# A change to a kernel

A Trainium2 kernel in Tile. Each change is traced through the code before it is run; then its result is given, and at the end why.

## The inputs

From the reference program:

~~~python
D_MODEL = 2048
BATCH = 1
SEQ = 512
DEPTH = 1
N_MIXERS = 2
GRID_W = 64
NA_HEADS = 16
NA_HEAD_DIM = D_MODEL // NA_HEADS
WIN_H = 8
WIN_W = 16
ML_PROJ_FACTOR = 2
ML_INNER = ML_PROJ_FACTOR * D_MODEL
ML_HEADS = 4
ML_HEAD_DIM = ML_INNER // ML_HEADS
ML_QKV_BLOCK = 4
ML_CONV_K = 4
ML_CHUNK = 64
MLP_HIDDEN = 4 * D_MODEL
RMS_EPS = 1e-6
LN_EPS = 1e-5
kernel_name = 'hybrid_natten_mlstm_encoder'
_drawn_inputs = setup_inputs
def setup_inputs(seed: int = 0) -> dict:
    key = jax.random.key(seed)
    ks = iter(jax.random.split(key, 32))
    nrm = lambda shape, s: jax.random.normal(next(ks), shape, jnp.float32) * s
    n_a = (DEPTH + N_MIXERS - 1) // N_MIXERS
    n_m = DEPTH // N_MIXERS
    D, I, NH = D_MODEL, ML_INNER, ML_HEADS
    f_bias = jnp.tile(jnp.linspace(3.0, 6.0, NH, dtype=jnp.float32), 2)
    return {
        'x': nrm((BATCH, SEQ, D), 1.0),
        'norm_mix': 1.0 + nrm((DEPTH, D), 0.02),
        'norm_mlp': 1.0 + nrm((DEPTH, D), 0.02),
        'na_w_qkv': nrm((n_a, D, 3 * D), D ** -0.5),
        'na_q_gain': 1.0 + nrm((n_a, NA_HEAD_DIM), 0.02),
        'na_k_gain': 1.0 + nrm((n_a, NA_HEAD_DIM), 0.02),
        'na_rel_bias': nrm((n_a, NA_HEADS, 2 * WIN_H - 1, 2 * WIN_W - 1), 0.1),
        'na_w_o': nrm((n_a, D, D), D ** -0.5),
        'ml_w_up': nrm((n_m, D, 2 * I), D ** -0.5),
        'ml_conv_w': nrm((n_m, ML_CONV_K, I), ML_CONV_K ** -0.5),
        'ml_conv_b': nrm((n_m, I), 0.02),
        'ml_w_q': nrm((n_m, I // ML_QKV_BLOCK, ML_QKV_BLOCK, ML_QKV_BLOCK), ML_QKV_BLOCK ** -0.5),
        'ml_w_k': nrm((n_m, I // ML_QKV_BLOCK, ML_QKV_BLOCK, ML_QKV_BLOCK), ML_QKV_BLOCK ** -0.5),
        'ml_w_v': nrm((n_m, I // ML_QKV_BLOCK, ML_QKV_BLOCK, ML_QKV_BLOCK), ML_QKV_BLOCK ** -0.5),
        'ml_w_ig': nrm((n_m, 3 * I, 2 * NH), (3 * I) ** -0.5),
        'ml_b_ig': nrm((n_m, 2 * NH), 0.1),
        'ml_w_fg': nrm((n_m, 3 * I, 2 * NH), (3 * I) ** -0.5),
        'ml_b_fg': f_bias[None, :] + nrm((n_m, 2 * NH), 0.1),
        'ml_out_norm': 1.0 + nrm((n_m, I), 0.02),
        'ml_skip': 1.0 + nrm((n_m, I), 0.02),
        'ml_w_down': nrm((n_m, I, D), I ** -0.5),
        'mlp_w1': nrm((DEPTH, D, MLP_HIDDEN), D ** -0.5),
        'mlp_w2': nrm((DEPTH, MLP_HIDDEN, D), MLP_HIDDEN ** -0.5),
    }
def setup_inputs(seed=0):
    import zlib
    import numpy as np
    out = dict(_drawn_inputs(seed))
    spreads = {}
    factors = {'norm_mix': 8.0,
     'norm_mlp': 8.889,
     'na_q_gain': 8.0,
     'na_k_gain': 8.0,
     'na_rel_bias': 3.809}
    for name, (base, spread) in spreads.items():
        noise = np.random.default_rng([zlib.crc32(name.encode()), seed]).standard_normal(out[name].shape)
        drawn = base * np.exp(spread * noise) if base else spread * noise
        out[name] = __import__('jax').numpy.asarray(drawn.astype(out[name].dtype))
    for name, factor in factors.items():
        out[name] = (out[name] * factor).astype(out[name].dtype)
    return out
~~~

## The kernel

This version passes the check below.

~~~python
from contextlib import ExitStack
import numpy as np
import concourse.bass as bass
import concourse.tile as tile
from concourse import mybir
from concourse.masks import make_identity
from concourse._compat import with_exitstack
F32 = mybir.dt.float32
F32R = mybir.dt.float32r
AF = mybir.ActivationFunctionType
ALU = mybir.AluOpType
AX = mybir.AxisListType
P = 128
T = 512
D = 2048
KT = D // P
ROWS, COLS = 8, 64
HEADS = 16
WIN_W = 16
HID = 8192
NCH = HID // D
QB = 4
NG = D // T
EPS = 1e-6
SCALE = float(P) ** -0.5
NEG = -3.0e38
KEYS = ((0, 3), (0, 1), (1, 2), (2, 3))
REACH = ((0, 1), (1, 2), (2, 3), (3, 0))
SPAN = ((0, 192, 64), (64, 320, 0), (192, 448, 0), (320, 512, 0))
class Unit:
    def __init__(self, name, src, act, done, kind):
        self.name, self.src, self.act, self.done, self.kind = name, src, act, done, kind
        self.n = KT // 4 if kind == "narrow" else KT
        self.raw, self.parts, self.ps = {}, {}, None
        self.load, self.before, self.after, self.lag = None, None, None, 0
@with_exitstack
def natten_mlp_kernel(ctx, tc, x_t, gains, w_qkv, bias, w_o, w1, w2, out_t):
    nc = tc.nc
    const = ctx.enter_context(tc.tile_pool(name="const", bufs=1))
    act = ctx.enter_context(tc.tile_pool(name="act", bufs=KT))
    res = ctx.enter_context(tc.tile_pool(name="res", bufs=KT))
    work = ctx.enter_context(tc.tile_pool(name="work", bufs=32))
    raw = ctx.enter_context(tc.tile_pool(name="raw", bufs=5))
    hl = ctx.enter_context(tc.tile_pool(name="hl", bufs=4))
    small = ctx.enter_context(tc.tile_pool(name="small", bufs=8))
    psum = ctx.enter_context(tc.tile_pool(name="psum", bufs=8, space=bass.MemoryType.PSUM))
    def wtile(name, dt=F32):
        return work.tile([P, T], dt, tag="w", name=name)
    def bank(name):
        return psum.tile([P, T], F32, tag="b", name=name)
    def ttile(name):
        return small.tile([P, T], F32, tag="t", name=name, bufs=2)
    def pair(in_act, name):
        if in_act:
            return (act.tile([P, T], F32R, tag="h", name=f"{name}h"), act.tile([P, T], F32R, tag="l", name=f"{name}l"))
        return wtile(f"{name}h", F32R), wtile(f"{name}l", F32R)
    def split(src, name, in_act=False, gain=None):
        h, l = pair(in_act, name)
        if gain is None:
            nc.scalar.activation(h, src, AF.Copy)
            nc.vector.tensor_tensor(out=l, in0=src, in1=h.bitcast(F32), op=ALU.subtract)
        else:
            nc.scalar.activation(h, src, AF.Copy, scale=gain)
            nc.vector.scalar_tensor_tensor(out=l, in0=src, scalar=gain, in1=h.bitcast(F32),
                                           op0=ALU.mult, op1=ALU.subtract)
        return h, l
    gain = const.tile([P, 2 * KT + 2], F32, name="gain")
    nc.scalar.dma_start(out=gain, in_=gains)
    g_mix, g_mlp = gain[:, :KT], gain[:, KT:2 * KT]
    g_q, g_k = gain[:, 2 * KT:2 * KT + 1], gain[:, 2 * KT + 1:]
    nc.scalar.preload_act_table_set("natural_log_exp_and_others")
    ident = const.tile([P, P], F32, name="ident")
    make_identity(nc, ident)
    ones_r = {}
    for n in (P, D):
        tmp = ttile(f"ones_{n}")
        nc.vector.memset(tmp[:, :P], 1.0 / n)
        ones_r[n] = const.tile([P, P], F32R, name=f"ones_r_{n}")
        nc.vector.tensor_copy(out=ones_r[n], in_=tmp[:, :P])
    eps = const.tile([P, 1], F32, name="eps")
    nc.vector.memset(eps, EPS)
    side = []
    pos = [0]
    def later(lag, fn):
        side.append((pos[0] + lag, fn))
    def run_side(until):
        while True:
            due = sorted((s for s in side if s[0] <= until), key=lambda s: s[0])
            if not due:
                return
            for s in due:
                side.remove(s)
                s[1]()
    def load_raw(u, i):
        if i % 2:
            return
        t = raw.tile([P, 2, T], F32, tag="raw", name=f"w_{u.name}_{i}")
        if u.load is not None and i == 0:
            for m in range(2):
                u.load(m)
                nc.sync.dma_start(out=t[:, m], in_=u.src[m * P:(m + 1) * P])
        elif u.kind != "narrow":
            nc.sync.dma_start(out=t, in_=u.src[i * P:(i + 2) * P].rearrange("(k p) n -> p k n", p=P))
        else:
            nc.sync.dma_start(out=t.rearrange("p a (k n) -> p (a k) n", n=P),
                              in_=u.src[i * T:(i + 2) * T].rearrange("(k p) n -> p k n", p=P))
        if u.load is not None and i:
            u.load(i)
            u.load(i + 1)
        u.raw[i], u.raw[i + 1] = t[:, 0], t[:, 1]
    def split_raw(u, i):
        h = hl.tile([P, T], F32R, tag="wh", name=f"wh_{u.name}_{i}")
        l = hl.tile([P, T], F32R, tag="wl", name=f"wl_{u.name}_{i}")
        s = u.raw.pop(i)
        nc.scalar.activation(h, s, AF.Copy)
        nc.vector.tensor_tensor(out=l, in0=s, in1=h.bitcast(F32), op=ALU.subtract)
        u.parts[i] = (h, l)
    def multiply(u, i):
        if u.ps is None:
            u.ps = [bank(f"mm_{u.name}_{j}") for j in range(1 if u.kind == "narrow" else 4)]
        wh, wl = u.parts.pop(i)
        for n in range(4):
            c = slice(n * P, (n + 1) * P)
            k, ps = (4 * i + n, u.ps[0]) if u.kind == "narrow" else (i, u.ps[n])
            ah, al = u.act[k]
            if u.kind == "tokens":
                ops = ((ah[:, c], wh), (ah[:, c], wl), (al[:, c], wh))
            else:
                ops = ((wh[:, c], ah), (wh[:, c], al), (wl[:, c], ah))
            for m, (a, b) in enumerate(ops):
                nc.tensor.matmul(out=ps, lhsT=a, rhs=b, start=(k == 0 and m == 0), stop=(k == KT - 1 and m == 2))
    def run(chunks):
        AHEAD, LOAD = 3, 9
        loaded = prepared = 0
        for n, (u, i) in enumerate(chunks):
            while loaded < min(n + LOAD + 1, len(chunks)):
                load_raw(*chunks[loaded])
                loaded += 1
            if u.before is not None:
                u.before(i)
            while prepared < min(n + AHEAD + 1, len(chunks)):
                split_raw(*chunks[prepared])
                prepared += 1
            multiply(u, i)
            pos[0] += 1
            if u.after is not None:
                u.after(i)
            if i == u.n - 1 and u.lag:
                later(u.lag, lambda u=u: u.done(u.ps))
            elif i == u.n - 1:
                u.done(u.ps)
            run_side(pos[0])
    rstd = const.tile([P, T], F32, name="rstd")
    def inverse_rms(sq, n, name, then, lag=2, in_act=False):
        sh, sl = split(sq, f"{name}s", in_act)
        def finish():
            ms = bank(f"ms_{name}")
            nc.tensor.matmul(out=ms, lhsT=ones_r[n], rhs=sh, start=True, stop=False)
            nc.tensor.matmul(out=ms, lhsT=ones_r[n], rhs=sl, start=False, stop=True)
            if in_act:
                y, r = (act.tile([P, T], F32, tag=t, name=f"{name}{t}") for t in "hl")
            else:
                y, r = wtile(f"{name}y"), wtile(f"{name}n")
            nc.scalar.activation(y, ms, AF.Ln, bias=eps)
            nc.scalar.activation(y, y, AF.Exp, scale=-0.5)
            nc.vector.scalar_tensor_tensor(out=r, in0=y, scalar=-0.5, in1=y, op0=ALU.mult, op1=ALU.mult)
            nc.vector.scalar_tensor_tensor(out=r, in0=ms, scalar=eps, in1=r, op0=ALU.add, op1=ALU.mult)
            nc.vector.scalar_tensor_tensor(out=r, in0=r, scalar=1.5, in1=y, op0=ALU.add, op1=ALU.mult)
            then(y, r)
        later(lag, finish)
    xa, xt = [], {}
    sq_sum = const.tile([P, T], F32, name="sq_sum")
    r_mix = const.tile([P, QB], F32, name="r_mix")
    def load_x(k):
        xt[k] = wtile(f"x_{k}")
        nc.sync.dma_start(out=xt[k], in_=x_t[k * P:(k + 1) * P])
    def enter_x(k):
        xa.append(split(xt[k], f"x{k}", in_act=True, gain=g_mix[:, k:k + 1]))
    def add_square(k, total, src, sq):
        nc.scalar.activation(sq if k else total, src, AF.Square)
        if k:
            nc.gpsimd.tensor_tensor(out=total, in0=total, in1=sq, op=ALU.add)
    def keep_rstd(y, r):
        nc.scalar.activation(rstd, r, AF.Copy)
        ps = bank("r_mix")
        for j in range(QB):
            nc.tensor.transpose(out=ps[:, j * P:(j + 1) * P], in_=r[:, j * P:(j + 1) * P], identity=ident)
        nc.vector.tensor_copy(out=r_mix, in_=ps[:, ::P])
    oa = [None] * HEADS
    heads_out = []
    vs = {}
    bts = {}
    def enter_heads(h0, h1):
        for h in range(h0, h1):
            oa[h] = split(heads_out[h], f"oa_{h}", in_act=True)
    def load_bias(h):
        if h < HEADS:
            bts[h] = wtile(f"bt_{h}")
            nc.sync.dma_start(out=bts[h], in_=bias[h])
    def v_done(g):
        def done(ps):
            vs[g] = [split(ps[j], f"v{g}_{j}", gain=r_mix[:, j:j + 1]) for j in range(QB)]
        return done
    class Head:
        def __init__(self, h):
            self.h = h
            self.p = {}
        def normed(self, which, gain, then=None):
            def done(ps):
                name = f"{which}{self.h}"
                q = wtile(f"{name}r")
                nc.vector.tensor_tensor(out=q, in0=ps[0], in1=rstd, op=ALU.mult)
                sq = wtile(f"{name}s")
                nc.scalar.activation(sq, q, AF.Square)
                def norm(y, r):
                    cut = 64 if which == "q" else 0
                    for dst, src in ((slice(cut, T), slice(0, T - cut)), (slice(0, cut), slice(T - cut, T))):
                        if src.start < T:
                            nc.vector.scalar_tensor_tensor(out=y[:, dst], in0=q[:, src], scalar=gain, in1=r[:, src],
                                                           op0=ALU.mult, op1=ALU.mult)
                    setattr(self, which, split(y, name))
                inverse_rms(sq, P, name, norm)
                if then is not None:
                    then()
            return done
        def attend(self):
            load_bias(self.h + 1)
            later(3, lambda: self.scores(0))
            later(4, lambda: self.scores(1))
            later(6, self.transposed)
            later(8, self.mix)
        def scores(self, n):
            h = self.h
            s = bank(f"s_{h}_{n}")
            for i in range(2):
                b = 2 * n + i
                q = [z[:, b * P:(b + 1) * P] for z in self.q]
                if b == 0:
                    k = [z.rearrange("p (n m) -> p n m", m=P)[:, 0::3, :] for z in self.k]
                else:
                    k = [z[:, (b - 1) * P:(b + 1) * P] for z in self.k]
                o = s[:, i * 256:(i + 1) * 256]
                nc.tensor.matmul(out=o, lhsT=q[0], rhs=k[0], start=True, stop=False)
                nc.tensor.matmul(out=o, lhsT=q[0], rhs=k[1], start=False, stop=False)
                nc.tensor.matmul(out=o, lhsT=q[1], rhs=k[0], start=False, stop=True)
            t = wtile(f"t_{h}_{n}")
            halves = [t[:, i * 256:(i + 1) * 256] for i in range(2)]
            if n == 0:
                nc.vector.scalar_tensor_tensor(out=t, in0=s, scalar=SCALE, in1=bts[h], op0=ALU.mult, op1=ALU.add)
            else:
                bt = bts.pop(h)
                for i in range(2):
                    nc.vector.scalar_tensor_tensor(out=halves[i], in0=s[:, i * 256:(i + 1) * 256], scalar=SCALE,
                                                   in1=bt[:, 256:], op0=ALU.mult, op1=ALU.add)
            st = small.tile([P, 6], F32, tag="st", name=f"st_{h}_{n}")
            nc.vector.tensor_reduce(out=st[:, 0:2], in_=t.rearrange("p (b k) -> p b k", b=2), axis=AX.X, op=ALU.max,
                                    negate=True)
            for i in range(2):
                nc.scalar.activation(halves[i], halves[i], AF.Exp, bias=st[:, i:i + 1], accum_out=st[:, 2 + i:3 + i])
            nc.vector.reciprocal(out=st[:, 4:6], in_=st[:, 2:4])
            for i in range(2):
                nc.vector.tensor_scalar(out=halves[i], in0=halves[i], scalar1=st[:, 4 + i:5 + i], scalar2=None,
                                        op0=ALU.mult)
                self.p[2 * n + i] = halves[i]
        def transposed(self):
            h, p = self.h, self.p
            self.pt = []
            for n in range(2):
                ps = bank(f"pt_{h}_{n}")
                for i in range(2):
                    tile_ = 2 * n + i
                    for m, b in enumerate(REACH[tile_]):
                        key = KEYS[b].index(tile_) * P
                        nc.tensor.transpose(out=ps[:, (2 * i + m) * P:(2 * i + m + 1) * P], in_=p[b][:, key:key + P],
                                            identity=ident)
                ph, pl = split(ps, f"p{h}_{n}")
                self.pt += [(ph[:, :256], pl[:, :256]), (ph[:, 256:], pl[:, 256:])]
        def mix(self):
            h = self.h
            o = bank(f"o_{h}")
            c = slice((h % 4) * P, (h % 4 + 1) * P)
            for n, (ph, pl) in enumerate(self.pt):
                vh, vl = (z[:, c] for z in vs[h // 4][n])
                q0, q1, off = SPAN[n]
                ph, pl, dst = ph[:, off:off + q1 - q0], pl[:, off:off + q1 - q0], o[:, q0:q1]
                for m, (a, b) in enumerate(((vh, ph), (vh, pl), (vl, ph))):
                    nc.tensor.matmul(out=dst, lhsT=a, rhs=b, start=(n + m == 0), stop=(n == 3 and m == 2),
                                     skip_group_check=True)
            r = res.tile([P, T], F32, tag="r", name=f"at_{h}")
            nc.scalar.activation(r, o, AF.Copy)
            heads_out.append(r)
            if h == HEADS - 1:
                enter_heads(h, HEADS)
    units = []
    for g in range(NG):
        u = Unit(f"v{g}", w_qkv[:, 2 * D + g * T:2 * D + (g + 1) * T], xa, v_done(g), "tokens")
        units.append(u)
        for h in range(4 * g, 4 * g + 4):
            hd = Head(h)
            units.append(Unit(f"q{h}", w_qkv[:, h * P:(h + 1) * P], xa, hd.normed("q", g_q), "narrow"))
            units.append(Unit(f"k{h}", w_qkv[:, D + h * P:D + (h + 1) * P], xa, hd.normed("k", g_k, hd.attend), "narrow"))
    def enter_ahead(i):
        for k in ((0, 1) if i == 0 else (i + 1,) if i + 1 < KT else ()):
            enter_x(k)
        if i == KT // 2:
            load_bias(0)
    def squares(i):
        add_square(i, sq_sum, xt[i], xt[i])
        if i == KT - 1:
            inverse_rms(sq_sum, D, "x", keep_rstd, lag=1)
    units[0].after = squares
    units[0].load, units[0].lag = load_x, 2
    units[0].before = enter_ahead
    units[-1].after = lambda i: later(1, lambda: enter_heads(4 * i, min(4 * i + 4, HEADS - 1)))
    acc, xb = [], []
    def load_residual(g):
        def before(i):
            if i == 0:
                for f in range(4 * g, 4 * g + 4):
                    acc.append(res.tile([P, T], F32, tag="r", name=f"acc_{f}"))
                    nc.sync.dma_start(out=acc[f], in_=x_t[f * P:(f + 1) * P])
        return before
    def o_done(g):
        def done(ps):
            for f in range(4 * g, 4 * g + 4):
                nc.vector.tensor_tensor(out=acc[f], in0=ps[f % 4], in1=acc[f], op=ALU.add)
                xb.append(split(acc[f], f"a{f}", gain=g_mlp[:, f:f + 1]))
                add_square(f, sq_sum, acc[f], ttile(f"asq_{f}") if f else None)
            if g == NG - 1:
                inverse_rms(sq_sum, D, "a", keep_rstd2, lag=3, in_act=True)
        return done
    def keep_rstd2(y, r):
        nc.scalar.activation(rstd, r, AF.Copy)
    for g in range(NG):
        u = Unit(f"o{g}", w_o[:, g * T:(g + 1) * T], oa, o_done(g), "wide")
        u.before = load_residual(g)
        units.append(u)
    ha = {}
    def h_done(c):
        def done(ps):
            for s in ps:
                z = ttile(f"z_{c}_{len(ha[c])}")
                nc.vector.scalar_tensor_tensor(out=z, in0=s, scalar=0.0, in1=rstd, op0=ALU.max, op1=ALU.mult)
                nc.scalar.activation(z, z, AF.Square)
                ha[c].append(split(z, f"ha_{c}_{len(ha[c])}", in_act=True))
        return done
    def y_done(c, f0):
        def done(ps):
            for f, s in enumerate(ps, f0):
                nc.vector.tensor_tensor(out=acc[f], in0=acc[f], in1=s, op=ALU.add)
                if c == NCH - 1:
                    nc.sync.dma_start(out=out_t[f * P:(f + 1) * P], in_=acc[f])
        return done
    for c in range(NCH):
        ha[c] = []
        for g in range(NG):
            col = c * D + g * T
            units.append(Unit(f"h{c}_{g}", w1[:, col:col + T], xb, h_done(c), "wide"))
        rows = slice(c * D, (c + 1) * D)
        for g in range(NG):
            if c == NCH - 1 and g == NG - 1:
                for f in range(4 * g, 4 * g + 4):
                    units.append(Unit(f"y{c}_{g}_{f}", w2[rows, f * P:(f + 1) * P], ha[c], y_done(c, f), "narrow"))
            else:
                units.append(Unit(f"y{c}_{g}", w2[rows, g * T:(g + 1) * T], ha[c], y_done(c, 4 * g), "wide"))
    run([(u, i) for u in units for i in range(u.n)])
    run_side(1 << 30)
def kernel(**inputs):
    import concourse.bacc as bacc
    from concourse.bass_utils import run_bass_kernel_spmd
    a = {k: np.asarray(v) for k, v in inputs.items()}
    rb = a["na_rel_bias"][0]
    bias = np.full((HEADS, P, 2 * 2 * P), NEG, np.float32)
    r = np.arange(ROWS)[:, None, None]
    i = np.arange(ROWS)[None, None, :]
    u = np.arange(WIN_W)[None, :, None]
    for cl in range(WIN_W):
        rows = slice(cl * ROWS, (cl + 1) * ROWS)
        first, off = (u - cl + 7, P) if cl < 8 else (u - (cl - 8) + 15, 0)
        bias[:, rows, off:off + P] = rb[:, i - r + 7 + 0 * u, first + 0 * (i + r)].reshape(HEADS, ROWS, P)
        off = 2 * P + cl * ROWS
        bias[:, rows, off:off + P] = rb[:, i - r + 7 + 0 * u, u + 7 + 0 * (i + r)].reshape(HEADS, ROWS, P)
    ins = {
        "x_t": a["x"].reshape(ROWS, COLS, D).transpose(2, 1, 0).reshape(D, T),
        "gains": np.concatenate([a["norm_mix"].reshape(KT, P), a["norm_mlp"].reshape(KT, P),
                                 a["na_q_gain"].reshape(1, P), a["na_k_gain"].reshape(1, P)]).T,
        "w_qkv": a["na_w_qkv"][0],
        "bias": bias,
        "w_o": a["na_w_o"][0],
        "w1": a["mlp_w1"][0],
        "w2": a["mlp_w2"][0],
    }
    nc = bacc.Bacc("TRN2", target_bir_lowering=False, num_devices=1)
    arrays, args = {}, []
    for name, v in ins.items():
        v = np.ascontiguousarray(v)
        arrays[f"in_{name}"] = v
        args.append(nc.dram_tensor(f"in_{name}", v.shape, mybir.dt.from_np(v.dtype), kind="ExternalInput").ap())
    out = nc.dram_tensor("out_0", (D, T), F32, kind="ExternalOutput").ap()
    with tile.TileContext(nc) as tc:
        natten_mlp_kernel(tc, *args, out)
    res = run_bass_kernel_spmd(nc, [arrays], core_ids=[0])
    y = res.results[0]["out_0"].reshape(D, COLS, ROWS).transpose(2, 1, 0)
    return np.ascontiguousarray(y).reshape(a["x"].shape)
~~~

## The check

Each version is built for the chip and then run in the instruction-level simulator with its race detector on. The run must end, and the outputs must be finite and agree with the reference within bounds. A version can fail by a data race, a semaphore race, a deadlock, NaN or inf, wrong values, a read of memory that it has not written, or a refusal by the build. The simulator fills memory that was never written with NaN and refuses most reads of bytes that still belong to an earlier tile. Tile gives a tile its slot at its first write; tiles of one tag take their slots in the order in which the code first writes them, while other ready work may be reordered; a deadlock over slots is found when the kernel is built.

## Change 1, to the kernel above

~~~diff
--- before.py
+++ after.py
@@ -25,6 +25,7 @@
 SCALE = float(P) ** -0.5
 NEG = -3.0e38
 KEYS = ((0, 3), (0, 1), (1, 2), (2, 3))
+STEP, WAIT, PAIR, LAST = 1, 3, 2, 15
 REACH = ((0, 1), (1, 2), (2, 3), (3, 0))
 SPAN = ((0, 192, 64), (64, 320, 0), (192, 448, 0), (320, 512, 0))
 class Unit:
@@ -54,13 +55,22 @@
         if in_act:
             return (act.tile([P, T], F32R, tag="h", name=f"{name}h"), act.tile([P, T], F32R, tag="l", name=f"{name}l"))
         return wtile(f"{name}h", F32R), wtile(f"{name}l", F32R)
-    def split(src, name, in_act=False, gain=None):
+    def split(*args, **kwargs):
+        steps = split_steps(*args, **kwargs)
+        while True:
+            try:
+                next(steps)
+            except StopIteration as end:
+                return end.value
+    def split_steps(src, name, in_act=False, gain=None):
         h, l = pair(in_act, name)
         if gain is None:
             nc.scalar.activation(h, src, AF.Copy)
+            yield STEP
             nc.vector.tensor_tensor(out=l, in0=src, in1=h.bitcast(F32), op=ALU.subtract)
         else:
             nc.scalar.activation(h, src, AF.Copy, scale=gain)
+            yield STEP
             nc.vector.scalar_tensor_tensor(out=l, in0=src, scalar=gain, in1=h.bitcast(F32),
                                            op0=ALU.mult, op1=ALU.subtract)
         return h, l
@@ -83,6 +93,10 @@
     pos = [0]
     def later(lag, fn):
         side.append((pos[0] + lag, fn))
+    def start(steps):
+        wait = next(steps, None)
+        if wait is not None:
+            later(wait, lambda: start(steps))
     def run_side(until):
         while True:
             due = sorted((s for s in side if s[0] <= until), key=lambda s: s[0])
@@ -112,9 +126,10 @@
         h = hl.tile([P, T], F32R, tag="wh", name=f"wh_{u.name}_{i}")
         l = hl.tile([P, T], F32R, tag="wl", name=f"wl_{u.name}_{i}")
         s = u.raw.pop(i)
+        u.parts[i] = (h, l)
         nc.scalar.activation(h, s, AF.Copy)
+        yield 2 * STEP
         nc.vector.tensor_tensor(out=l, in0=s, in1=h.bitcast(F32), op=ALU.subtract)
-        u.parts[i] = (h, l)
     def multiply(u, i):
         if u.ps is None:
             u.ps = [bank(f"mm_{u.name}_{j}") for j in range(1 if u.kind == "narrow" else 4)]
@@ -129,6 +144,9 @@
                 ops = ((wh[:, c], ah), (wh[:, c], al), (wl[:, c], ah))
             for m, (a, b) in enumerate(ops):
                 nc.tensor.matmul(out=ps, lhsT=a, rhs=b, start=(k == 0 and m == 0), stop=(k == KT - 1 and m == 2))
+            pos[0] += 1
+            if n < 3:
+                run_side(pos[0])
     def run(chunks):
         AHEAD, LOAD = 3, 9
         loaded = prepared = 0
@@ -139,10 +157,9 @@
             if u.before is not None:
                 u.before(i)
             while prepared < min(n + AHEAD + 1, len(chunks)):
-                split_raw(*chunks[prepared])
+                start(split_raw(*chunks[prepared]))
                 prepared += 1
             multiply(u, i)
-            pos[0] += 1
             if u.after is not None:
                 u.after(i)
             if i == u.n - 1 and u.lag:
@@ -151,23 +168,33 @@
                 u.done(u.ps)
             run_side(pos[0])
     rstd = const.tile([P, T], F32, name="rstd")
-    def inverse_rms(sq, n, name, then, lag=2, in_act=False):
-        sh, sl = split(sq, f"{name}s", in_act)
-        def finish():
-            ms = bank(f"ms_{name}")
-            nc.tensor.matmul(out=ms, lhsT=ones_r[n], rhs=sh, start=True, stop=False)
-            nc.tensor.matmul(out=ms, lhsT=ones_r[n], rhs=sl, start=False, stop=True)
-            if in_act:
-                y, r = (act.tile([P, T], F32, tag=t, name=f"{name}{t}") for t in "hl")
-            else:
-                y, r = wtile(f"{name}y"), wtile(f"{name}n")
-            nc.scalar.activation(y, ms, AF.Ln, bias=eps)
-            nc.scalar.activation(y, y, AF.Exp, scale=-0.5)
-            nc.vector.scalar_tensor_tensor(out=r, in0=y, scalar=-0.5, in1=y, op0=ALU.mult, op1=ALU.mult)
-            nc.vector.scalar_tensor_tensor(out=r, in0=ms, scalar=eps, in1=r, op0=ALU.add, op1=ALU.mult)
-            nc.vector.scalar_tensor_tensor(out=r, in0=r, scalar=1.5, in1=y, op0=ALU.add, op1=ALU.mult)
-            then(y, r)
-        later(lag, finish)
+    def inverse_rms(sq, n, name, new):
+        half = P // 2
+        t = ttile(f"{name}t")
+        nc.scalar.activation(t[:half], sq[half:], AF.Copy)
+        yield STEP
+        nc.vector.tensor_tensor(out=t[:half], in0=t[:half], in1=sq[:half], op=ALU.add)
+        yield STEP
+        parts = new(f"{name}s", F32R)
+        nc.scalar.activation(parts[:half], t[:half], AF.Copy)
+        yield STEP
+        nc.vector.tensor_tensor(out=parts[half:], in0=t[:half], in1=parts[:half].bitcast(F32), op=ALU.subtract)
+        yield WAIT
+        ms = bank(f"ms_{name}")
+        nc.tensor.matmul(out=ms, lhsT=ones_r[n], rhs=parts, start=True, stop=True)
+        yield STEP
+        y, r = new(f"{name}y", F32), new(f"{name}n", F32)
+        nc.scalar.activation(y, ms, AF.Ln, bias=eps)
+        yield STEP
+        nc.scalar.activation(y, y, AF.Exp, scale=-0.5)
+        yield STEP
+        nc.scalar.activation(r, y, AF.Square, scale=0.5 ** 0.5)
+        yield STEP
+        nc.vector.scalar_tensor_tensor(out=r, in0=ms, scalar=eps, in1=r, op0=ALU.add, op1=ALU.mult)
+        yield STEP
+        nc.vector.scalar_tensor_tensor(out=r, in0=r, scalar=-1.5, in1=y, op0=ALU.add, op1=ALU.mult)
+        yield STEP
+        return r, y
     xa, xt = [], {}
     sq_sum = const.tile([P, T], F32, name="sq_sum")
     r_mix = const.tile([P, QB], F32, name="r_mix")
@@ -180,11 +207,12 @@
         nc.scalar.activation(sq if k else total, src, AF.Square)
         if k:
             nc.gpsimd.tensor_tensor(out=total, in0=total, in1=sq, op=ALU.add)
-    def keep_rstd(y, r):
-        nc.scalar.activation(rstd, r, AF.Copy)
+    def norm_x():
+        r, _ = yield from inverse_rms(sq_sum, D, "x", wtile)
+        nc.scalar.activation(rstd, r, AF.Copy, scale=-1.0)
         ps = bank("r_mix")
         for j in range(QB):
-            nc.tensor.transpose(out=ps[:, j * P:(j + 1) * P], in_=r[:, j * P:(j + 1) * P], identity=ident)
+            nc.tensor.transpose(out=ps[:, j * P:(j + 1) * P], in_=rstd[:, j * P:(j + 1) * P], identity=ident)
         nc.vector.tensor_copy(out=r_mix, in_=ps[:, ::P])
     oa = [None] * HEADS
     heads_out = []
@@ -205,30 +233,62 @@
         def __init__(self, h):
             self.h = h
             self.p = {}
-        def normed(self, which, gain, then=None):
-            def done(ps):
-                name = f"{which}{self.h}"
-                q = wtile(f"{name}r")
-                nc.vector.tensor_tensor(out=q, in0=ps[0], in1=rstd, op=ALU.mult)
-                sq = wtile(f"{name}s")
-                nc.scalar.activation(sq, q, AF.Square)
-                def norm(y, r):
-                    cut = 64 if which == "q" else 0
-                    for dst, src in ((slice(cut, T), slice(0, T - cut)), (slice(0, cut), slice(T - cut, T))):
-                        if src.start < T:
-                            nc.vector.scalar_tensor_tensor(out=y[:, dst], in0=q[:, src], scalar=gain, in1=r[:, src],
-                                                           op0=ALU.mult, op1=ALU.mult)
-                    setattr(self, which, split(y, name))
-                inverse_rms(sq, P, name, norm)
-                if then is not None:
-                    then()
-            return done
-        def attend(self):
-            load_bias(self.h + 1)
-            later(3, lambda: self.scores(0))
-            later(4, lambda: self.scores(1))
-            later(6, self.transposed)
-            later(8, self.mix)
+        def normed(self, which, gain, ps):
+            name = f"{which}{self.h}"
+            q = wtile(f"{name}r")
+            nc.vector.tensor_tensor(out=q, in0=ps[0], in1=rstd, op=ALU.mult)
+            yield STEP
+            sq = ttile(f"{name}q")
+            nc.scalar.activation(sq, q, AF.Square)
+            yield STEP
+            r, y = yield from inverse_rms(sq, P, name, wtile)
+            cut = 64 if which == "q" else 0
+            for dst, src in ((slice(cut, T), slice(0, T - cut)), (slice(0, cut), slice(T - cut, T))):
+                if src.start < T:
+                    nc.vector.scalar_tensor_tensor(out=y[:, dst], in0=q[:, src], scalar=gain, in1=r[:, src],
+                                                   op0=ALU.mult, op1=ALU.mult)
+            yield STEP
+            return (yield from split_steps(y, name))
+        def query(self, ps):
+            self.q = yield from self.normed("q", g_q, ps)
+        def attend(self, ps):
+            h = self.h
+            load_bias(h + 1)
+            self.k = yield from self.normed("k", g_k, ps)
+            yield WAIT
+            start(self.scores(0))
+            yield PAIR
+            yield from self.scores(1)
+            yield WAIT
+            pt = []
+            for n in range(2):
+                ps = bank(f"pt_{h}_{n}")
+                for i, tile_ in enumerate((2 * n, 2 * n + 1)):
+                    for m, b in enumerate(REACH[tile_]):
+                        key = KEYS[b].index(tile_) * P
+                        nc.tensor.transpose(out=ps[:, (2 * i + m) * P:(2 * i + m + 1) * P],
+                                            in_=self.p[b][:, key:key + P], identity=ident)
+                pt.append(ps)
+            yield STEP
+            for n in range(2):
+                ph, pl = yield from split_steps(pt[n], f"p{h}_{n}")
+                pt += [(ph[:, :256], pl[:, :256]), (ph[:, 256:], pl[:, 256:])]
+            yield WAIT
+            o = bank(f"o_{h}")
+            c = slice((h % 4) * P, (h % 4 + 1) * P)
+            for n, (ph, pl) in enumerate(pt[2:]):
+                vh, vl = (z[:, c] for z in vs[h // 4][n])
+                q0, q1, off = SPAN[n]
+                ph, pl, dst = ph[:, off:off + q1 - q0], pl[:, off:off + q1 - q0], o[:, q0:q1]
+                for m, (a, b) in enumerate(((vh, ph), (vh, pl), (vl, ph))):
+                    nc.tensor.matmul(out=dst, lhsT=a, rhs=b, start=(n + m == 0), stop=(n == 3 and m == 2),
+                                     skip_group_check=True)
+            yield STEP
+            r = res.tile([P, T], F32, tag="r", name=f"at_{h}")
+            nc.scalar.activation(r, o, AF.Copy)
+            heads_out.append(r)
+            if h == HEADS - 1:
+                enter_heads(h, HEADS)
         def scores(self, n):
             h = self.h
             s = bank(f"s_{h}_{n}")
@@ -243,6 +303,7 @@
                 nc.tensor.matmul(out=o, lhsT=q[0], rhs=k[0], start=True, stop=False)
                 nc.tensor.matmul(out=o, lhsT=q[0], rhs=k[1], start=False, stop=False)
                 nc.tensor.matmul(out=o, lhsT=q[1], rhs=k[0], start=False, stop=True)
+            yield STEP
             t = wtile(f"t_{h}_{n}")
             halves = [t[:, i * 256:(i + 1) * 256] for i in range(2)]
             if n == 0:
@@ -252,53 +313,29 @@
                 for i in range(2):
                     nc.vector.scalar_tensor_tensor(out=halves[i], in0=s[:, i * 256:(i + 1) * 256], scalar=SCALE,
                                                    in1=bt[:, 256:], op0=ALU.mult, op1=ALU.add)
+            yield STEP
             st = small.tile([P, 6], F32, tag="st", name=f"st_{h}_{n}")
             nc.vector.tensor_reduce(out=st[:, 0:2], in_=t.rearrange("p (b k) -> p b k", b=2), axis=AX.X, op=ALU.max,
                                     negate=True)
+            yield STEP
             for i in range(2):
                 nc.scalar.activation(halves[i], halves[i], AF.Exp, bias=st[:, i:i + 1], accum_out=st[:, 2 + i:3 + i])
+            yield STEP
             nc.vector.reciprocal(out=st[:, 4:6], in_=st[:, 2:4])
             for i in range(2):
                 nc.vector.tensor_scalar(out=halves[i], in0=halves[i], scalar1=st[:, 4 + i:5 + i], scalar2=None,
                                         op0=ALU.mult)
                 self.p[2 * n + i] = halves[i]
-        def transposed(self):
-            h, p = self.h, self.p
-            self.pt = []
-            for n in range(2):
-                ps = bank(f"pt_{h}_{n}")
-                for i in range(2):
-                    tile_ = 2 * n + i
-                    for m, b in enumerate(REACH[tile_]):
-                        key = KEYS[b].index(tile_) * P
-                        nc.tensor.transpose(out=ps[:, (2 * i + m) * P:(2 * i + m + 1) * P], in_=p[b][:, key:key + P],
-                                            identity=ident)
-                ph, pl = split(ps, f"p{h}_{n}")
-                self.pt += [(ph[:, :256], pl[:, :256]), (ph[:, 256:], pl[:, 256:])]
-        def mix(self):
-            h = self.h
-            o = bank(f"o_{h}")
-            c = slice((h % 4) * P, (h % 4 + 1) * P)
-            for n, (ph, pl) in enumerate(self.pt):
-                vh, vl = (z[:, c] for z in vs[h // 4][n])
-                q0, q1, off = SPAN[n]
-                ph, pl, dst = ph[:, off:off + q1 - q0], pl[:, off:off + q1 - q0], o[:, q0:q1]
-                for m, (a, b) in enumerate(((vh, ph), (vh, pl), (vl, ph))):
-                    nc.tensor.matmul(out=dst, lhsT=a, rhs=b, start=(n + m == 0), stop=(n == 3 and m == 2),
-                                     skip_group_check=True)
-            r = res.tile([P, T], F32, tag="r", name=f"at_{h}")
-            nc.scalar.activation(r, o, AF.Copy)
-            heads_out.append(r)
-            if h == HEADS - 1:
-                enter_heads(h, HEADS)
+    def run_on(steps):
+        return lambda ps: start(steps(ps))
     units = []
     for g in range(NG):
         u = Unit(f"v{g}", w_qkv[:, 2 * D + g * T:2 * D + (g + 1) * T], xa, v_done(g), "tokens")
         units.append(u)
         for h in range(4 * g, 4 * g + 4):
             hd = Head(h)
-            units.append(Unit(f"q{h}", w_qkv[:, h * P:(h + 1) * P], xa, hd.normed("q", g_q), "narrow"))
-            units.append(Unit(f"k{h}", w_qkv[:, D + h * P:D + (h + 1) * P], xa, hd.normed("k", g_k, hd.attend), "narrow"))
+            units.append(Unit(f"q{h}", w_qkv[:, h * P:(h + 1) * P], xa, run_on(hd.query), "narrow"))
+            units.append(Unit(f"k{h}", w_qkv[:, D + h * P:D + (h + 1) * P], xa, run_on(hd.attend), "narrow"))
     def enter_ahead(i):
         for k in ((0, 1) if i == 0 else (i + 1,) if i + 1 < KT else ()):
             enter_x(k)
@@ -307,11 +344,11 @@
     def squares(i):
         add_square(i, sq_sum, xt[i], xt[i])
         if i == KT - 1:
-            inverse_rms(sq_sum, D, "x", keep_rstd, lag=1)
+            start(norm_x())
     units[0].after = squares
-    units[0].load, units[0].lag = load_x, 2
+    units[0].load, units[0].lag = load_x, 12 * STEP + WAIT + 2
     units[0].before = enter_ahead
-    units[-1].after = lambda i: later(1, lambda: enter_heads(4 * i, min(4 * i + 4, HEADS - 1)))
+    units[-1].after = lambda i: later(1 if i < 3 else LAST, lambda: enter_heads(4 * i, min(4 * i + 4, HEADS - 1)))
     acc, xb = [], []
     def load_residual(g):
         def before(i):
@@ -327,10 +364,12 @@
                 xb.append(split(acc[f], f"a{f}", gain=g_mlp[:, f:f + 1]))
                 add_square(f, sq_sum, acc[f], ttile(f"asq_{f}") if f else None)
             if g == NG - 1:
-                inverse_rms(sq_sum, D, "a", keep_rstd2, lag=3, in_act=True)
+                start(norm_a())
         return done
-    def keep_rstd2(y, r):
-        nc.scalar.activation(rstd, r, AF.Copy)
+    def norm_a():
+        yield 8
+        r, _ = yield from inverse_rms(sq_sum, D, "a", lambda name, dt: act.tile([P, T], dt, tag="h", name=name))
+        nc.scalar.activation(rstd, r, AF.Copy, scale=-1.0)
     for g in range(NG):
         u = Unit(f"o{g}", w_o[:, g * T:(g + 1) * T], oa, o_done(g), "wide")
         u.before = load_residual(g)
~~~

### Trace

1. Hunks in order.
   - Constants `STEP, WAIT, PAIR, LAST = 1, 3, 2, 15`.
   - `split` becomes a driver over the generator `split_steps`; it touches tags "h", "l" and "w".
   - `start` is added, which requeues a generator through `later`.
   - `split_raw` becomes a generator: `u.parts[i]` is set first, and tag "wl" is written after a yield.
   - `multiply` advances `pos` per quarter and runs side work; `run` calls `start(split_raw(...))`.
   - `inverse_rms` folds 128 partitions to 64 and packs high and low parts into one F32R tile. It uses tags "t", "w" or "h", and one bank.
   - `norm_x`, `norm_a`, `normed`, `query`, `attend` and `scores` become generators over banks and tags "w", "h", "l", "t", "st" and "r".
   - `units[0].lag` becomes 17, and the last `enter_heads` lag becomes 15.

2. `split`. It calls `next(steps)` until `StopIteration` and returns `end.value`, so `(h, l)` comes back with both writes already issued. The direct callers `enter_x`, `v_done`, `o_done`, `h_done` and `enter_heads` keep their former order. This closes.

3. `inverse_rms` arithmetic. `t[:half]` takes `sq[64:]`, then adds `sq[:64]`; both vector inputs start at partition 0, so they share a quadrant. `parts[:half]` is the rounded sum and `parts[half:]` its remainder. All 128 rows are therefore written before the matmul with `ones_r[n]`, which sums both halves. Next `r` = 0.5 y², then (ms+eps)·r, then (r−1.5)·y, which is the negative of the old result. `rstd` is copied with `scale=-1.0`, and `r_mix` transposes `rstd`. For q and k both signs are negative, so the product of scores keeps its sign. This closes.

4. The timing of `norm_x`. The yields in `inverse_rms` total 1+1+1+3+1+1+1+1+1+1 = 12. `squares(15)` starts at `pos` 64, so `rstd` and `r_mix` are written at 76. v0's `done` runs at 64+17 = 81, and q0 finishes at 80. Both readers come later, which settles the question.

5. Heads. q0 is done at 80, and its normalisation takes 1+1+12+1+1 = 16, ending at 96. k0 is done at 96 and ends at 112. `scores(0)` starts at 115 and ends at 119; `scores(1)` runs from 117 to 121, so `self.p` is complete when the transposes run at 124. `pt` starts with two banks, then four pairs are appended, and `pt[2:]` are those four. Mixing is at about 130 and `heads_out` grows at 131. At the tail, head 14 ends about 3 positions after the last k unit and `enter_heads` fires at 15, so its entry exists. Head 15 ends about 35 positions after, before o0's chunk 15 at 60. This closes.

6. `split_raw` in steady state. Does `wl` exist before the matmuls read it? At chunk n the loop prepares chunk n+3, with `pos` = 4n. The activation writes `wh`, `yield 2 * STEP` gives 2, and `later` stores 4n+2. In chunk n, `run_side` at 4n+2 writes `wl` of chunk n+3, whose first read is at 4n+12. For n = 10: prepared 13, written at 42, first read at 52. Four slots of "wl" hold chunks n to n+3, and chunk n−1 has issued all its reads. In the steady state the order is sound.

7. `split_raw` at the first trip. For n = 0, `while prepared < min(n + AHEAD + 1, len(chunks))` prepares chunks 0, 1, 2 and 3 at `pos` 0. Each `start` runs the generator as far as `yield 2 * STEP` and queues the rest for position 2. So after the loop, `u.parts[0]` holds `(h, l)`, `h` has been written, and `l` has no write.

8. Could something drain the side list before `multiply(u, 0)`? The lines between are only `start(...)`, `prepared += 1` and `multiply(u, i)`. `u.before(0)` is `enter_ahead`, which runs earlier and splits x tiles only. Neither `load_raw` nor `start` calls `run_side`. Nothing drains it.

9. `multiply(v0, 0)`. `wh, wl = u.parts.pop(i)`. The kind is "tokens", so `ops = ((ah[:, c], wh), (ah[:, c], wl), (al[:, c], wh))`. At quarter n = 0 the second matmul reads `wl` as `rhs`; then `pos` is 1 and `run_side(1)` finds items due only at 2. At quarter n = 1 `wl` is read again; then `pos` is 2 and `run_side(2)` runs `nc.vector.tensor_tensor(out=l, ...)`. Two matmuls of the kernel's first chunk therefore name `wl_v0_0` before its only write is issued.

10. Does dependency tracking save it? Tile's orderings follow the order in which the code issues accesses, so the later write can only be ordered after these reads, not before them. Nor does an earlier tenant exist: `wl_v0_0` is the first tile of tag "wl", with no bytes of its own until that write. Chunks 1 to 3 get their `wl` at `pos` 2 too, ahead of their first reads at 4, 8 and 12, so the fault is confined to chunk 0. In the old code the subtract was issued inside `split_raw`, before `multiply`; that is the order that was lost.

11. Remaining places. Before the v0 banks are released, v0's four banks plus `ms_x`, `r_mix` and q0's bank make seven, within eight. The "t" tag has two slots; `sq` of a head is last read about two positions after its write, and q and k of a head are 16 positions apart. Neither produces an earlier failure.

12. Weighing. The unwritten read of `wl_v0_0` is in the first matmul group, on every schedule, and no printed line orders a write ahead of it. If the bytes were consumed they would be NaN in the v0 banks, but the unwritten read itself comes first. The forecast is a read of memory never written.

Verdict before the run: it reads memory that it has not written, or goes out of bounds (chance of passing: 4 in 100).

### Result

The version read memory that it had not written, or went out of bounds.

~~~text
RuntimeError: Attempt to read data for sbuf tensor wl_v0_0_140 (id: 36) accessed memory that's uninitialized
~~~

## Trying a fix

Steps 7 to 9 found this fault: the uninitialized `wl_v0_0_140` is the low part of v0's chunk 0, whose subtract waits behind `yield 2 * STEP` until position 2. A repair must issue it before `multiply(v0, 0)`; dropping that wait at position 0 alone keeps later splits staggered.

~~~diff
--- before.py
+++ after.py
@@ -129,5 +129,6 @@
         u.parts[i] = (h, l)
         nc.scalar.activation(h, s, AF.Copy)
-        yield 2 * STEP
+        if pos[0]:
+            yield 2 * STEP
         nc.vector.tensor_tensor(out=l, in0=s, in1=h.bitcast(F32), op=ALU.subtract)
     def multiply(u, i):
~~~

At position 0 the generators for chunks 0 to 3 now finish inside `start`, so all four "wl" slots are written before the first matmul. Chunk 4 starts at position 4, writes at 6 and is read at 16. No tile is added. The remaining risk is a fault later in the run that the first one hid; the recount of head 14, complete 3 positions after the last k unit against a lag of 15, speaks against one. Chance of passing: 87 in 100.

The patched version passed the check.

The run confirms the cause: with the subtract of the first four chunks issued at position 0, the version passes, though it was not run on a chip. The patch cures the fault. It gives up the deferred subtract for chunks 1 to 3 as well, whose first reads at 4, 8 and 12 already came after position 2. The run does not test each of the change's other hunks alone.

## Why change 1 failed

The rule comes from the code and the message: for most reads, the write of the bytes read must be issued before the code issues that read.

A chip would be harmed too: two of the first chunk's matmuls would add to v0 products of bytes that no instruction had yet written as `wl_v0_0`. The failing version was not run on a chip.

The trace in hindsight. Steps 7 to 9 decided it, and both runs bear them out.

Step 11 is false in "make seven": k0's first matmuls are issued at position 80, before v0's `done` at 81, so v0's four banks, `ms_x`, `r_mix`, q0 and k0 make eight. That still fits `bufs=8`.

The trace named no second fault. The failing version stopped in the first chunk; the patched version ran to the end and showed none.

To carry over. When a preparation step is changed to defer a write, check the first trip, where the consumer may follow at once, and compare the position of the write with that of the first read.
